# A change to a kernel

A Trainium2 kernel in Tile. Each change is traced through the code before it is run; then its result is given, and at the end why.

## The inputs

From the reference program:

~~~python
D_MODEL = 1024
BATCH = 1
SEQ = 1024
DEPTH = 1
DEC_BATCH = 8
DEC_SEQ = 4
PAST_LEN = 1024
PAGE_SIZE = 128
CHUNK = 128
A_GROUPS = 4
A_GROUP_DIM = 128
A_WIDTH = A_GROUPS * A_GROUP_DIM
HEAD_DIM = 64
KV_HEADS = 4
DIL_PAIRS = ((128, 1), (512, 4), (2048, 16))
N_DIL = len(DIL_PAIRS)
Q_HEADS = N_DIL * KV_HEADS
Q_W = Q_HEADS * HEAD_DIM
KV_W = KV_HEADS * HEAD_DIM
BAND = 128
MAX_WINDOW = 2048
C_WIDTH = 512
CONV_W = 3
D_FF = -(-(8 * D_MODEL) // (3 * 256)) * 256
EPS = 1e-6
SPLIT_SIZES = (A_WIDTH, A_WIDTH, Q_W, KV_W, KV_W, C_WIDTH, C_WIDTH, C_WIDTH, D_MODEL, D_MODEL, D_MODEL)
SPLIT_IDX = tuple(sum(SPLIT_SIZES[:i + 1]) for i in range(len(SPLIT_SIZES) - 1))
IN_W = sum(SPLIT_SIZES)
kernel_name = 'hybrid_gated_gmlp_dilated_conv_decoder_step'
_drawn_inputs = setup_inputs
def setup_inputs(seed: int = 0) -> dict:
    key = jax.random.key(seed)
    ks = jax.random.split(key, 24)
    f32 = jnp.float32
    def nrm(i, shape, scale):
        return jax.random.normal(ks[i], shape, f32) * scale
    win = min(MAX_WINDOW, PAST_LEN)
    return {
        'x_prompt': nrm(0, (BATCH, SEQ, D_MODEL), 1.0),
        'x_sample': nrm(1, (DEC_BATCH, DEC_SEQ, D_MODEL), 1.0),
        'cache_k_win': nrm(2, (DEPTH, DEC_BATCH, win, KV_HEADS, HEAD_DIM), 1.0),
        'cache_v_win': nrm(3, (DEPTH, DEC_BATCH, win, KV_HEADS, HEAD_DIM), 1.0),
        'state_conv': nrm(4, (DEPTH, DEC_BATCH, CONV_W - 1, C_WIDTH), 1.0),
        'g_pre_mix': 1.0 + nrm(5, (DEPTH, D_MODEL), 0.02),
        'g_post_mix': 1.0 + nrm(6, (DEPTH, D_MODEL), 0.02),
        'g_pre_ffn': 1.0 + nrm(7, (DEPTH, D_MODEL), 0.02),
        'g_post_ffn': 1.0 + nrm(8, (DEPTH, D_MODEL), 0.02),
        'w_in': nrm(9, (DEPTH, D_MODEL, IN_W), D_MODEL ** -0.5),
        'a_ln_g': 1.0 + nrm(10, (DEPTH, A_WIDTH), 0.02),
        'a_ln_b': nrm(11, (DEPTH, A_WIDTH), 0.02),
        'a_ws': nrm(12, (DEPTH, A_GROUPS, CHUNK, CHUNK), CHUNK ** -0.5),
        'a_bs': 1.0 + nrm(13, (DEPTH, A_GROUPS, CHUNK), 0.02),
        'c_conv_w': nrm(14, (DEPTH, CONV_W, C_WIDTH), CONV_W ** -0.5),
        'c_conv_b': nrm(15, (DEPTH, C_WIDTH), 0.02),
        'w_br_a': nrm(16, (DEPTH, A_WIDTH, D_MODEL), A_WIDTH ** -0.5),
        'w_br_b': nrm(17, (DEPTH, KV_W, D_MODEL), KV_W ** -0.5),
        'w_br_c': nrm(18, (DEPTH, C_WIDTH, D_MODEL), C_WIDTH ** -0.5),
        'b_gate': nrm(19, (DEPTH, 3 * D_MODEL), 0.02),
        'w_o': nrm(20, (DEPTH, D_MODEL, D_MODEL), D_MODEL ** -0.5),
        'w_ff_gate': nrm(21, (DEPTH, D_MODEL, D_FF), D_MODEL ** -0.5),
        'w_ff_up': nrm(22, (DEPTH, D_MODEL, D_FF), D_MODEL ** -0.5),
        'w_ff_down': nrm(23, (DEPTH, D_FF, D_MODEL), D_FF ** -0.5),
    }
def setup_inputs(seed=0):
    import zlib
    import numpy as np
    out = dict(_drawn_inputs(seed))
    spreads = {}
    factors = {'g_post_mix': 3.324,
     'g_pre_ffn': 3.443,
     'g_post_ffn': 56.138,
     'a_ln_g': 19.941,
     'a_ln_b': 20.26,
     'a_bs': 6.192,
     'c_conv_b': 4.378,
     'b_gate': 8.0}
    for name, (base, spread) in spreads.items():
        noise = np.random.default_rng([zlib.crc32(name.encode()), seed]).standard_normal(out[name].shape)
        drawn = base * np.exp(spread * noise) if base else spread * noise
        out[name] = jnp.asarray(drawn.astype(out[name].dtype))
    for name, factor in factors.items():
        out[name] = (out[name] * factor).astype(out[name].dtype)
    return out
~~~

## The kernel

This version passes the check below. Parts that the changes do not touch are left out, as marked.

~~~python
from contextlib import ExitStack, nullcontext
from itertools import chain
import concourse.bass as bass
import concourse.tile as tile
from concourse import mybir
from concourse._compat import with_exitstack
F32 = mybir.dt.float32
F32R = mybir.dt.float32r
AF = mybir.ActivationFunctionType
ALU = mybir.AluOpType
AX = mybir.AxisListType
P = 128
D = 1024
KD = D // P
TP = 1024
TS = 32
T = TP + TS
NB = 3
BW = T // NB
PB = (BW, BW, TP - 2 * BW)
LW = BW
QW = T // 4
QP = 288
H = 64
NKV = 4
AW = 512
FF = 2816
NF = FF // P
DIL = (1, 4, 16)
EPS = 1e-6
NEG = -1.0e30
REFETCH = 4
NKS = 672
SLOPES = [[2.0 ** (-8.0 * (g * NKV + h + 1) / 12.0) * DIL[g] for h in range(NKV)] for g in range(3)]
U_K, U_UA, U_Q, U_C, U_G = 0, 2, 6, 12, 24
U_BA, U_BC, U_BB = 48, 52, 56
U_O, U_FF = 58, 66
N_UNITS = U_FF + 2 * NF
NP = NF // 2
NC = (NP + 1) // 2
def _unit_order():
    n = [(u, False) for u in range(U_G)]
    n[U_UA + 1] = (U_UA + 1, True)
    n += [(u, False) for u in (U_G, U_G + 1, )]
    n += [(U_BA, False), (U_BB, False), (U_BA + 1, False), (U_BA + 2, False), (U_BB + 1, False), (U_BA + 3, False)]
    n += [(u, False) for u in range(U_BC, U_BC + 4)]
    n += [(U_O + f, f >= REFETCH) for f in range(KD)]
    n += [(U_O + f, False) for f in range(REFETCH)] * 3
    return n
@with_exitstack
def tile_decoder_step(ctx: ExitStack, tc: tile.TileContext, i, o):
    nc = tc.nc
    SB, PS = bass.MemoryType.SB, bass.MemoryType.PSUM
    cp = ctx.enter_context(tc.tile_pool(name="cp", bufs=1))
    up = ctx.enter_context(tc.tile_pool(name="up", bufs=32))
    wp = ctx.enter_context(tc.tile_pool(name="wp", bufs=3))
    sp = ctx.enter_context(tc.tile_pool(name="sp", bufs=2))
    front = ExitStack()
    vp = front.enter_context(tc.tile_pool(name="vp", bufs=3))
    banked = ExitStack()
    pp = banked.enter_context(tc.tile_pool(name="pp", bufs=2, space=PS))
    dp = ctx.enter_context(tc.tile_pool(name="dp", bufs=1, space=bass.MemoryType.DRAM))
    serial = [0]
    def nm(s):
        serial[0] += 1
        return f"{s}_{serial[0]}"
    def U(dt=F32, w=T):
        return up.tile([P, w], dt, tag="U", name=nm("U"))
    def V(dt=F32):
        return vp.tile([P, T], dt, tag="V", name=nm("V"))
    banks = {"mm": 2, "s": 4, "t": 1, "o": 1}
    turn = [0]
    def psum(tag=None):
        if tag is None:
            turn[0] += 1
            tag = ("mm", "s", "s")[turn[0] % 3]
        return pp.tile([P, 512], F32, tag=tag, name=nm(tag), bufs=banks[tag])
    def norm_bank():
        return psum("t")
    def const(name, shape, src=None, dt=F32):
        t = cp.tile(shape, dt, tag=name, name=name)
        if src is not None:
            fill(t, src)
        return t
    def small(shape, tag, bufs=2, dt=F32):
        return sp.tile(shape, dt, tag=tag, name=nm(tag), bufs=bufs)
    def tmp(tag="ta"):
        return small([P, 2 * QW], tag, 3)
    def claim(*tiles):
        for t in tiles:
            nc.gpsimd.memset(t[:, :1].bitcast(F32), 0.0)
    def split(x, hi, lo, eng=None):
        nc.scalar.copy(hi, x)
        (eng or nc.vector).tensor_tensor(out=lo, in0=x, in1=hi.bitcast(F32), op=ALU.subtract)
    as_written = [False]
    def matmul(*a, **k):
        ins = nc.tensor.matmul(*a, **k)
        return tc.keep_in_program_order(ins) if as_written[0] else ins
    def mm3(out, w, x, start, stop, onto=False):
        matmul(out, w[0], x[0], start=start, stop=False, skip_group_check=onto)
        matmul(out, w[0], x[1], start=False, stop=False, skip_group_check=onto)
        matmul(out, w[1], x[0], start=False, stop=stop, skip_group_check=onto)
    order = _unit_order()
    ready, fetched, pace = [], [0], [None]
    def load(n):
        raw = wp.tile([P, 1024], F32, tag="wr", name=nm("wr"), bufs=3)
        pace[0] = nc.sync.dma_start(out=raw, in_=i["w"][n])
        return raw
    def fill(out, in_):
        with tc.issue_after(pace[0].ins):
            nc.sync.dma_start(out=out, in_=in_)
    def fetch(n, spare=False, raw=None):
        raw = raw or load(n)
        if spare:
            kept = U_O <= n < U_O + REFETCH + 2
            hi, lo = (V(F32R) if kept else U(F32R))[:, :1024], (V(F32R) if n == U_O + REFETCH else U(F32R))[:, :1024]
        else:
            hi = wp.tile([P, 1024], F32R, tag="wh", name=nm("wh"), bufs=3)
            lo = wp.tile([P, 1024], F32R, tag="wl", name=nm("wl"), bufs=3)
        split(raw, hi, lo)
        return hi, lo
    def ahead(n):
        while len(ready) < n and fetched[0] < len(order):
            m, spare = order[fetched[0]]
            ready.append((m, fetch(m, spare)))
            fetched[0] += 1
    def unit(n, more=1):
        ahead(1 + more)
        m, halves = ready.pop(0)
        assert m == n, (m, n)
        return halves
    def bs(b):
        return slice(b * BW, (b + 1) * BW)
# ... lines 134 to 137 left out
    last = nc.scalar.activation(small([P, 12], "r4")[:, :4], ones[:, :4], AF.Square)
    def rstd(*sums, out=None, soon=True):
        w = sums[0].shape[-1]
        n = w // 32
        ps = norm_bank()
        with tc.high_priority() if soon else nullcontext():
            for q, s in enumerate(sums):
                matmul(ps[:, :w], ones, s, start=q == 0, stop=q == len(sums) - 1)
        t = tmp("tb")[:, :w]
        nc.vector.transpose(t, ps[:, :w])
        r = small([P, 12], "r4")[:, :n]
# ... lines 149 to 158 left out
    G_PM, G_QM, G_PF, G_QF, V_BG, V_CW, V_CB = 0, 8, 16, 24, 32, 56, 68
    def vec(off):
        return vecs[:, off : off + 1]
    h_hi = [U(F32R) for _ in range(KD)]
    h_lo = [U(F32R) for _ in range(KD)]
    def load_blk(src, parts=1, ts=None):
        ts = ts or [U() for _ in range(3)]
        for q in range(3):
            n = min(3, KD - 3 * q)
            step = n if parts == 1 else 1
            for c in range(0, n, step):
                nc.sync.dma_start(
                    out=ts[q][:, c * BW : (c + step) * BW], in_=src[:, 3 * q + c : 3 * q + c + step, :]
                )
        return ts
    def blk(ts, k):
        return ts[k // 3][:, (k % 3) * BW : (k % 3 + 1) * BW]
    def first_sums(xt):
        sums = []
        for q in range(2):
            ssum = small([P, LW], "ssum", 3)[:, :BW]
            for k in range(4 * q, 4 * q + 4):
                sq = ssum if k % 4 == 0 else tmp()[:, :BW]
                nc.scalar.activation(sq, blk(xt, k), AF.Square)
                if k % 4:
                    nc.vector.tensor_add(ssum, ssum, sq)
            sums.append(ssum)
        return sums
    def proj(w, b, ps):
        for k in range(KD):
            c = slice(k * P, (k + 1) * P)
            mm3(
                ps[:, :BW],
                (w[0][:, c], w[1][:, c]),
                (h_hi[k][:, bs(b)], h_lo[k][:, bs(b)]),
                k == 0,
                k == KD - 1,
            )
# ... lines 197 to 199 left out
    after = [last.ins]
    def then(f, *args):
        with tc.issue_after(after[0]):
            return f(*args)
    def scale_in(xt, k0, k1):
        for k in range(k0, k1):
            x, hi, lo = blk(xt, k), h_hi[k][:, bs(0)], h_lo[k][:, bs(0)]
            with tc.issue_after(after[0]):
                last = nc.scalar.activation(hi, x, AF.Copy, scale=vec(G_PM + k))
            after[0] = last.ins
            nc.vector.scalar_tensor_tensor(
                out=lo, in0=x, scalar=vec(G_PM + k), in1=hi.bitcast(F32), op0=ALU.mult, op1=ALU.subtract
            )
    def rows_norm(b, xt):
        rstd(*then(first_sums, xt), out=rb[:, bs(b)], soon=False)
    h_dram = dp.tile([P, KD, T], F32, tag="h_dram", name="h_dram")
    def normed(b, xt):
        for k in range(KD):
            x = blk(xt, k)
            nc.vector.scalar_tensor_tensor(
                out=x, in0=x, scalar=vec(G_PM + k), in1=rb[:, bs(b)], op0=ALU.mult, op1=ALU.mult
            )
            split(x, h_hi[k][:, bs(b)], h_lo[k][:, bs(b)])
# ... lines 223 to 230 left out
    raw = [wp.tile([P, 1024], F32, tag="wr", name=nm("wr"), bufs=3)]
# ... lines 232 to 237 left out
    w4 = [[wp.tile([P, 1024], F32R, tag=t, name=nm(t), bufs=3) for t in ("wh", "wl")]]
# ... lines 239 to 247 left out
    for b in range(NB):
        pss = [psum() for _ in range(4)]
        for f in range(2):
            proj(w4[f], b, pss[f])
# ... lines 252 to 258 left out
        for f in range(4):
            dst, ps = (kT[f] if f < 2 else uT[f - 2])[:, bs(b)], pss[f][:, :BW]
            if b == 0:
                nc.vector.tensor_tensor(out=dst, in0=ps, in1=rb[:, bs(0)], op=ALU.mult)
                ps = dst
            elif f < 2:
# ... lines 265 to 270 left out
    HV = (AW + 256) // 2
    def wv_half(c):
        wv = []
        for k2 in range(KD // 2):
            raw = wp.tile([P, 1024], F32, tag="wr", name=nm("wr"), bufs=3)
            nc.sync.dma_start(out=raw[:, : 2 * HV], in_=i["wv"][c, k2])
            hi, lo = U(F32R), U(F32R)
            split(raw[:, : 2 * HV], hi[:, : 2 * HV], lo[:, : 2 * HV])
            for q in range(2):
                wv.append((hi[:, q * HV : (q + 1) * HV], lo[:, q * HV : (q + 1) * HV]))
        return wv
    hs = wp.tile([P, 1024], F32R, tag="wh", name=nm("wh"), bufs=3)
# ... lines 283 to 289 left out
    v_dram = dp.tile([TP, 256], F32, tag="v_dram", name="v_dram")
    v_smp = const("v_smp", [TS, 256])
    gv = [U(F32, 1024) for _ in range(5)]
    def gvt(n):
        return gv[n // 2][:, (n % 2) * AW : (n % 2 + 1) * AW]
    mv = const("mv", [P, 9, 2])
    nc.vector.memset(mv, 1.0)
    def va_stats(n, rows):
        st = small([P, 6], "bst")
        nc.vector.bn_stats(out=st[:rows], in_=gvt(n)[:rows])
        nc.vector.bn_aggr(out=mv[:rows, n, :], in_=st[:rows])
# ... lines 301 to 356 left out
        fill=0.0,
# ... lines 358 to 365 left out
        fill=0.0,
# ... lines 367 to 389 left out
    outs = dp.tile([10, P, T], F32, tag="outs", name="outs")
# ... lines 391 to 404 left out
        ps = psum("s")
# ... lines 406 to 415 left out
    st_dram = dp.tile([TP, 3, 8], F32, tag="st_dram", name="st_dram")
    oT = [[None, None] for _ in range(3)]
    def regroup(dst, ps, g, b):
        d, n0, n = DIL[g], b * BW, PB[b]
        nc.vector.tensor_scalar(
            out=dst[:, :TP].rearrange("p (c a) -> p c a", c=d)[:, :, n0 // d : (n0 + n) // d],
            in0=ps[:, :n].rearrange("p (a c) -> p c a", c=d),
            scalar1=H ** -0.5,
            scalar2=None,
            op0=ALU.mult,
        )
# ... lines 427 to 446 left out
    for g in range(3):
# ... lines 448 to 475 left out
        for hp in range(2):
# ... lines 477 to 503 left out
            for n in range(8):
# ... lines 505 to 508 left out
                if n % 2 == 0:
                    pss = [psum("s"), psum("s")]
                pt = tmp()[:, :512].rearrange("p (h k) -> p h k", h=2)
                nmax = small([P, 2], "nmax", 4)
                for h in range(2):
                    hs_ = slice(h * 64, (h + 1) * 64)
                    ps = pss[h][:, (n % 2) * 256 : (n % 2) * 256 + nk * P]
                    nc.tensor.matmul(
                        ps,
                        qT[hs_, n * P : (n + 1) * P],
                        kg[hp][hs_, k0 : k0 + nk * P],
                        start=True,
                        stop=True,
                    )
                    nc.vector.tensor_tensor_reduce(
# ... lines 524 to 527 left out
                        scalar=-3.0e38,
                        op0=ALU.add,
                        op1=ALU.max,
                        accum_out=stg[:, n, hp * 2 + h : hp * 2 + h + 1],
                    )
                nc.vector.tensor_scalar(
                    out=nmax, in0=stg[:, n, hp * 2 : hp * 2 + 2], scalar1=-1.0, scalar2=None, op0=ALU.mult
                )
                for h in range(2):
# ... lines 537 to 543 left out
                    )
                tp = psum("t")
                for h in range(2):
                    for c in range(nk):
                        at = (h * nk + c) * P
                        last = nc.tensor.transpose(tp[:, at : at + P], pt[:, h, c * P : (c + 1) * P], ident)
                pT = tmp("tb")
                nc.vector.tensor_copy(pT[:, : 2 * nk * P], tp[:, : 2 * nk * P])
                late.append((n, nk, pT))
                if n % 2 and n > 1:
                    with tc.issue_after(last.ins):
                        for _ in range(2):
# ... lines 556 to 574 left out
    def sample_set(se):
        hp, bg = se // 2, se % 2
        msk = U()
        fill(msk[:, :NKS], i["maskS"][se])
        kv = [U() for _ in range(5)]
        for q in range(5):
            fill(kv[q][:, :1024], i["kv"][hp, bg, q])
        if se == 0:
            fill(hmask, i["hmask"])
        for _ in range(3):
            yield
        pa, pb = psum("s"), psum("s")
        rows = [slice(32 * j, 32 * j + 32) for j in range(4)]
        qb = [qs[:, hp, bg * 4 + j, :] for j in range(4)]
        for j, r in enumerate(rows):
            nc.tensor.matmul(
                pa[r, :512], qb[j], kv[j // 2][:, (j % 2) * 512 : (j % 2 + 1) * 512], start=True, stop=True
            )
        for j, r in enumerate(rows):
            nc.tensor.matmul(pb[r, :P], qb[j], kv[2][:, j * P : (j + 1) * P], start=True, stop=True)
        for j, r in enumerate(rows):
            nc.tensor.matmul(pb[r, P : P + TS], qb[j], kS[:, hp, :], start=True, stop=True)
        s = msk
        m0 = small([P, 1], "m0")
        m = stS[:, 0, se : se + 1]
        nc.vector.tensor_tensor_reduce(
            out=s[:, :512], in0=pa, in1=msk[:, :512], scale=1.0, scalar=-3.0e38,
            op0=ALU.add, op1=ALU.max, accum_out=m0,
        )
        nc.vector.tensor_tensor_reduce(
            out=s[:, 512:NKS], in0=pb[:, :160], in1=msk[:, 512:NKS], scale=1.0, scalar=m0,
            op0=ALU.add, op1=ALU.max, accum_out=m,
        )
        nm_ = small([P, 1], "nms")
        nc.vector.tensor_scalar(out=nm_, in0=m, scalar1=-1.0, scalar2=None, op0=ALU.mult)
        nc.scalar.activation(
            s[:, :NKS], s[:, :NKS], AF.Exp, bias=nm_, accum_out=stS[:, 1, se : se + 1]
        )
        yield
        pT = U()
        tp = psum("t")
        for c in range(4):
            nc.tensor.transpose(tp[:, c * P : (c + 1) * P], s[:, c * P : (c + 1) * P], ident)
        nc.vector.tensor_copy(pT[:, :512], tp)
        tp = psum("t")
        nc.tensor.transpose(tp[:, :P], s[:, 512:640], ident)
        nc.tensor.transpose(tp[:TS, P : 2 * P], s[:, 640:NKS], ident)
        nc.vector.tensor_copy(pT[:, 512:640], tp[:, :P])
        nc.vector.tensor_copy(pT[:TS, 640:768], tp[:TS, P : 2 * P])
        yield
        po = psum("o")
        for c in range(5):
            for j, r in enumerate(rows):
                m = j * 5 + c + 4
                vc = kv[2 + m // 8][:, (m % 8) * P : (m % 8 + 1) * P]
                nc.tensor.matmul(
                    po[r, :P], pT[:, c * P + 32 * j : c * P + 32 * j + 32], vc,
                    start=c == 0, stop=False,
                )
        for j, r in enumerate(rows):
            nc.tensor.matmul(
                po[r, :P], pT[:TS, 640 + 32 * j : 640 + 32 * j + 32], v_smp[:, hp * P : (hp + 1) * P],
                start=False, stop=True,
            )
        nc.scalar.copy(oS[:, se, :], po[:, :P])
        yield
    def branch_in(o0, nk, xs):
        ts = [U() for _ in range(nk)]
        for k, t in enumerate(ts):
            fill(t, outs[o0 + k])
        for t in ts:
            yield
            xs.append((U(F32R), U(F32R)))
            split(t, *xs[-1])
    def mix_groups():
# ... lines 650 to 666 left out
        for g in range(3):
            dst = den if g == 0 else dtmp
            nc.vector.tensor_tensor(out=dst, in0=rw[:, :, g * 4 : g * 4 + 4], in1=dn[g], op=ALU.mult)
            if g:
                nc.vector.tensor_add(den, den, dtmp)
        nc.vector.reciprocal(den, den)
        for g in range(3):
            s = rw[:, :, g * 4 : g * 4 + 4]
            nc.vector.tensor_tensor(out=s, in0=s, in1=den, op=ALU.mult)
        yield
        yield
        rT = U(F32R, TP)[:12], U(F32R, TP)[:12]
        for half in range(2):
            tp = psum("t")
            for n in range(4):
                nc.tensor.transpose(tp[:12, n * P : (n + 1) * P], rw[:, half * 4 + n, :], ident)
# ... lines 683 to 686 left out
        for hp in range(2):
            for g in range(3):
                for half in range(2):
                    ps = psum("s")
                    for q in range(2):
                        nc.tensor.matmul(
# ... lines 693 to 703 left out
                    if g == 0:
                        nc.vector.tensor_tensor(out=dst, in0=ps, in1=oT[0][hp][:, half * 512 : (half + 1) * 512], op=ALU.mult)
                    else:
                        t5 = tmp("tb")[:, :512]
                        nc.vector.tensor_tensor(
                            out=t5.rearrange("p (a c) -> p a c", c=d), in0=psv, in1=src, op=ALU.mult
                        )
                        nc.vector.tensor_add(dst, dst, t5)
                yield
            nc.scalar.dma_start(out=outs[4 + hp][:, :TP], in_=ob[hp][:, :TP])
    def sample_sum():
        tp = psum("t")
        nc.tensor.transpose(tp[:4, :P], stS[:, 0, :], ident)
        nc.tensor.transpose(tp[:4, P : 2 * P], stS[:, 1, :], ident)
        sT = tmp()[:4, : 2 * P]
        nc.vector.tensor_copy(sT, tp[:4, : 2 * P])
        mv4 = sT[:, :P].rearrange("p (j g x) -> p j g x", j=4, x=8)
# ... lines 721 to 724 left out
        nc.vector.tensor_tensor(out=mxs, in0=mxs, in1=mv4[:, :, 2, :], op=ALU.max)
        ws = tmp()[:4, :P]
        nc.vector.memset(ws, 0.0)
        wv4 = ws.rearrange("p (j g x) -> p j g x", j=4, x=8)
        for g in range(3):
            nc.vector.tensor_tensor(out=wv4[:, :, g, :], in0=mv4[:, :, g, :], in1=mxs, op=ALU.subtract)
        nc.scalar.activation(ws, ws, AF.Exp)
        dsum = small([4, 4, 8], "dsum", 1)
        dt2 = small([4, 4, 8], "dt2", 1)
        for g in range(3):
            dst = dsum if g == 0 else dt2
            nc.vector.tensor_tensor(out=dst, in0=wv4[:, :, g, :], in1=dv4[:, :, g, :], op=ALU.mult)
            if g:
                nc.vector.tensor_add(dsum, dsum, dt2)
        nc.vector.reciprocal(dsum, dsum)
        for g in range(3):
            nc.vector.tensor_tensor(out=wv4[:, :, g, :], in0=wv4[:, :, g, :], in1=dsum, op=ALU.mult)
        yield
        tp = psum("t")
        nc.tensor.transpose(tp[:, :4], ws, ident[:4, :4])
        rS = small([P, 4], "rS", 1)
        nc.vector.tensor_copy(rS, tp[:, :4])
        for hp in range(2):
            yield
            ps = psum("t")
            for bg in range(2):
                se = hp * 2 + bg
                nc.vector.scalar_tensor_tensor(
                    out=oS[:, se, :], in0=oS[:, se, :], scalar=rS[:, se : se + 1], in1=hmask, op0=ALU.mult, op1=ALU.mult
                )
                nc.tensor.matmul(ps[:, bg * 16 : bg * 16 + 16], oS[:, se, :], selS, start=True, stop=True)
            obs = small([P, TS], "obs")
            nc.scalar.copy(obs, ps[:, :TS])
            nc.scalar.dma_start(out=outs[4 + hp][:, TP:], in_=obs)
    cst = const("cst", [P, 4, 8, 2], i["cst"])
    convo = const("convo", [P, 4, 18])
    def conv(f, z, yb):
        zs = small([P, 8, 6], "zs")
        nc.vector.tensor_copy(zs[:, :, 0:2], cst[:, f])
        nc.vector.tensor_copy(zs[:, :, 2:6], z[:, TP:].rearrange("p (b t) -> p b t", t=4))
        nc.vector.tensor_copy(convo[:, f, 0:2], z[:, TP - 2 : TP])
        nc.vector.tensor_copy(convo[:, f, 2:18].rearrange("p (b t) -> p b t", t=2), zs[:, :, 4:6])
        yield
        y = V()
        cw = [vec(V_CW + 3 * f + t) for t in range(3)]
        cb_ = vec(V_CB + f)
        nc.vector.tensor_scalar(
            out=y[:, :TP], in0=z[:, :TP], scalar1=cw[2], scalar2=cb_, op0=ALU.mult, op1=ALU.add
        )
        ys = y[:, TP:].rearrange("p (b t) -> p b t", t=4)
        nc.vector.tensor_scalar(
            out=ys, in0=zs[:, :, 2:6], scalar1=cw[2], scalar2=cb_, op0=ALU.mult, op1=ALU.add
        )
        for s in (1, 2):
            nc.vector.scalar_tensor_tensor(
                out=y[:, s:TP], in0=z[:, : TP - s], scalar=cw[2 - s], in1=y[:, s:TP], op0=ALU.mult, op1=ALU.add
            )
            nc.vector.scalar_tensor_tensor(
                out=ys, in0=zs[:, :, 2 - s : 6 - s], scalar=cw[2 - s], in1=ys, op0=ALU.mult, op1=ALU.add
            )
            yield
        nc.vector.tensor_mul(y, y, yb)
        nc.scalar.dma_start(out=outs[6 + f], in_=y)
        if f == 3:
            nc.scalar.dma_start(out=o["conv"], in_=convo)
        yield
    attn = chain(mix_groups(), *(sample_set(se) for se in range(4)), sample_sum())
    taps = iter(())
    def tick():
        next(taps, None)
        next(attn, None)
    sets = [[None] * 8, [None] * 8]
    def qs_(q):
        return slice(q * QW, (q + 1) * QW)
    def put(n, x, s):
        hi, lo = U(F32R), U(F32R)
        split(x, hi, lo)
        sets[s][n] = [(hi[:, qs_(k)], lo[:, qs_(k)]) for k in range(4)]
    def halves(s, b11, b21, b12, b22):
        def sub(out, a, b):
            nc.vector.tensor_tensor(out=out, in0=a, in1=b, op=ALU.subtract)
        sub(b12, b12, b11)
        sub(b22, b22, b12)
        yield
        sub(b11, b22, b11)
        sub(b21, b21, b22)
        put(2, b22, s)
        yield
        put(3, b11, s)
        put(4, b12, s)
        yield
        put(5, b21, s)
        yield
    turns, wx = {"wr": 0, "wh": 0, "wl": 0}, None
    def ring(tag, dt=F32R):
        turns[tag] += wx is not None
        if turns[tag] % 4 == 1:
            return wx.tile([P, 1024], dt, tag=tag + "x", name=nm(tag), bufs=1)
        return wp.tile([P, 1024], dt, tag=tag, name=nm(tag), bufs=3)
    def pair():
        return pf.tile([P, 1024], F32, tag="pair", name=nm("pair"), bufs=4)
    def raw_unit(n):
        t = ring("wr", F32)
        pace[0] = nc.sync.dma_start(out=t, in_=i["w"][n])
        return t
    def halved(n0, n1, spare):
        r0, r1 = raw_unit(n0), raw_unit(n1)
        a, b = slice(0, 512), slice(512, 1024)
        out = {}
        def parts(n, x, tiles, c):
            hi, lo = tiles[0][:, c], tiles[1][:, c]
            split(x, hi, lo)
            out[n] = hi, lo
        def total(out, x, y, op):
            nc.vector.tensor_tensor(out=out, in0=x, in1=y, op=op)
        t = ring("wh"), ring("wl")
        parts(0, r0[:, a], t, a)
        s1 = tmp("tb")[:, :512]
        total(s1, r1[:, a], r1[:, b], ALU.add)
        total(r1[:, a], r0[:, a], r1[:, a], ALU.subtract)
        total(r0[:, a], s1, r0[:, a], ALU.subtract)
        parts(2, r0[:, a], t, b)
        t = ring("wh"), ring("wl")
        parts(1, r0[:, b], t, a)
        parts(3, r1[:, a], t, b)
        total(r0[:, b], r0[:, b], r0[:, a], ALU.subtract)
        h1 = spare(F32R)
        split(s1, h1[:, a], h1[:, b])
        out[4] = h1[:, a], h1[:, b]
        t = ring("wh"), ring("wl")
        parts(5, r1[:, b], t, a)
        parts(6, r0[:, b], t, b)
        return out
    def banks_for(ss):
        return psum() if len(ss) == 1 else pair()
    def product(ps, w, n, ss, start=True):
        for e, s in enumerate(ss):
            out = ps[:, e * 512 : e * 512 + QW]
            for k in range(4):
                c = slice(k * P, (k + 1) * P)
                mm3(out, (w[n][0][:, c], w[n][1][:, c]), sets[s][n][k], start and k == 0, k == 3, onto=not start)
    def by_set(x, ss):
        return x.rearrange("p (s h t) -> p s h t", s=2, h=2)[:, ss[0] : ss[0] + len(ss)]
    beside = [iter(())]
    def seven(w, ss, c11, c22, c21, c12):
        n = len(ss)
        def view(ps):
            return ps.rearrange("p (s t) -> p s t", s=n)[:, :, :QW]
        def e(tag):
            return tmp(tag).rearrange("p (s t) -> p s t", s=2)[:, :n]
        def add(out, ps, y):
            nc.vector.tensor_tensor(out=out, in0=view(ps), in1=y, op=ALU.add)
        p1, u2, u3 = e("ta"), e("tb"), e("ta")
        A, B = banks_for(ss), banks_for(ss)
        product(A, w, 0, ss)
        nc.scalar.copy(p1, view(A))
        next(beside[0], None)
        product(B, w, 2, ss)
        add(u2, B, p1)
        next(beside[0], None)
        product(A, w, 1, ss, start=False)
        c11(view(A))
        next(beside[0], None)
        C, E = banks_for(ss), banks_for(ss)
        product(C, w, 3, ss)
        add(u3, C, u2)
        product(E, w, 4, ss)
        t22 = c22(None)
        t22 = e("tb") if t22 is None else t22
        add(t22, E, u3)
        c22(t22)
        product(C, w, 5, ss, start=False)
        c21(view(C), u2)
        product(E, w, 6, ss, start=False)
        c12(view(E), u2, t22)
    def left(gen):
        for _ in gen:
            pass
    def quarters(s):
        ts = []
        for q in (2 * s, 2 * s + 1):
            for c in range(2):
                t = (V if q == 2 and c else U)()
                fill(t.rearrange("p (f t) -> p f t", f=4), h_dram[:, 4 * c : 4 * c + 4, qs_(q)])
                ts.append(t)
        return ts
    others = iter(())
    for f in range(4):
        z, yb = U(), U()
        for q, dst in enumerate((z, yb)):
            w = unit(U_C + 3 * f + q)
            for b in range(NB):
                ps = psum("mm")
                proj(w, b, ps)
                nc.scalar.copy(dst[:, bs(b)], ps[:, :BW])
                tick()
                if f == 3:
                    next(others, None)
        w = unit(U_C + 3 * f + 2)
        for b in range(NB):
            ps = psum("mm")
            proj(w, b, ps)
            nc.vector.tensor_tensor(out=z[:, bs(b)], in0=ps[:, :BW], in1=z[:, bs(b)], op=ALU.mult)
            tick()
        left(taps)
        taps = conv(f, z, yb)
        if f == 2:
            left(attn)
            others = halves(0, *quarters(0))
    left(others)
    sig_dram = dp.tile([24, P, T], F32, tag="sig_dram", name="sig_dram")
    def bias_of(u):
        return vec(V_BG + (u if u < 8 else u + 8 if u < 16 else u - 8))
    def sigmoid(out, ps, u):
        nc.scalar.activation(out, ps, AF.Sigmoid, bias=bias_of(u))
    for s in range(2):
        even, odd = qs_(2 * s), qs_(2 * s + 1)
        sets[s][0] = [(h_hi[k][:, even], h_lo[k][:, even]) for k in range(4)]
        sets[s][1] = [(h_hi[k][:, even], h_lo[k][:, even]) for k in range(4, KD)]
        sets[s][6] = [(h_hi[k][:, odd], h_lo[k][:, odd]) for k in range(4, KD)]
    as_written[0] = True
    for u in range(2):
        sig, w = V(), unit(U_G + u)
        for b in range(NB):
            ps = psum()
            proj(w, b, ps)
            sigmoid(sig[:, bs(b)], ps[:, :BW], u)
            if u == 0 and b == 0:
                left(taps)
                others = halves(1, *quarters(1))
            next(others, None)
        nc.scalar.dma_start(out=sig_dram[u], in_=sig)
    left(others)
    banked.close()
    mid = ExitStack()
    pf = mid.enter_context(tc.tile_pool(name="pf0", bufs=4, space=PS, reuse_waits="tile"))
    def gates(w, u, ss, a0, a1):
        v0, v1 = by_set(a0, ss), by_set(a1, ss)
        def add(out, ps, u2, u):
            nc.vector.tensor_tensor(out=out, in0=ps, in1=u2, op=ALU.add)
            sigmoid(out, out, u)
        def c22(t):
            if t is not None:
                sigmoid(t, t, u + 1)
            return v1[:, :, 1]
        seven(
            w, ss, lambda ps: sigmoid(v0[:, :, 0], ps, u), c22,
            lambda ps, u2: add(v1[:, :, 0], ps, u2, u + 1),
            lambda ps, u2, t: add(v0[:, :, 1], ps, u2, u),
        )
    for u in range(2, 24, 2):
        w = halved(U_G + u, U_G + u + 1, V)
        a0, a1 = V(), V()
        gates(w, u, (0, 1), a0, a1)
        nc.scalar.dma_start(out=sig_dram[u], in_=a0)
        nc.scalar.dma_start(out=sig_dram[u + 1], in_=a1)
    mid.close()
    banked = ExitStack()
    pp = banked.enter_context(tc.tile_pool(name="pp1", bufs=2, space=PS, reuse_waits="tile"))
    mg = []
    def gated(u):
        sig = V()
        fill(sig, sig_dram[u])
        return sig
    def merge(j, ts, sig, w, xs, first=False):
        ps = psum()[:, : ts.stop - ts.start]
        nk = len(xs)
        for k in range(nk):
            c = ((j % (KD // nk)) * nk + k) * P
            mm3(
                ps, (w[0][:, c : c + P], w[1][:, c : c + P]), (xs[k][0][:, ts], xs[k][1][:, ts]),
                k == 0, k == nk - 1,
            )
        dst, s = mg[j][:, ts], sig[:, ts]
        nc.vector.tensor_tensor(out=dst if first else s, in0=ps, in1=s, op=ALU.mult)
        if not first:
            nc.vector.tensor_add(dst, dst, s)
    xs_a, xs_b, xs_c = [], [], []
    coming = chain(branch_in(0, 4, xs_a), branch_in(4, 2, xs_b), branch_in(6, 4, xs_c))
    for _ in range(7):
        next(coming)
    for j in range(KD):
        sig_a, sig_b = gated(j), gated(16 + j)
        if j % 2 == 0:
            wa = unit(U_BA + j // 2)
        if j % 4 == 0:
            wb = unit(U_BB + j // 4)
        mg.append(U())
        for b in range(NB):
            merge(j, bs(b), sig_a, wa, xs_a, True)
        for b in range(NB):
            merge(j, bs(b), sig_b, wb, xs_b)
        next(coming, None)
    left(coming)
    def qblk(ts, k):
        return ts[k // 4][:, (k % 4) * QW : (k % 4 + 1) * QW]
    mx_hi, mx_lo = ([[U(F32R), U(F32R)] for _ in range(4)] for _ in range(2))
    for j in range(KD):
        sig = gated(8 + j)
        if j % 2 == 0:
            wbr = unit(U_BC + j // 2)
        if j < KD - 1:
            for b in range(NB):
                merge(j, bs(b), sig, wbr, xs_c)
        for q in range(4):
            if j == KD - 1:
                merge(j, qs_(q), sig, wbr, xs_c)
            split(mg[j][:, qs_(q)], qblk(mx_hi[q], j), qblk(mx_lo[q], j))
    x1_dram = dp.tile([P, KD, T], F32, tag="x1_dram", name="x1_dram")
    mixes, held, squares = [None] * 4, [], [None]
    def wo_mm(q, f0, f1):
        if f0 == 0:
            mixes[q] = [U(), U()], [U(), U()], tmp("tb")
            first = qblk(mixes[q - 1][0] if q else mx_hi[0], 0)[:, :1].bitcast(F32)
            for t in (*mixes[q][0], *mixes[q][1]):
                nc.scalar.copy(t[:, :1], first)
            for c in range(2):
                nc.sync.dma_start(out=mixes[q][1][c], in_=i["xQ"][q, c])
        mix, _, ssum = mixes[q]
        for f in range(f0, f1):
            if q == 0 or f < REFETCH:
                w = unit(U_O + f)
                if f >= REFETCH:
                    held.append(w)
            else:
                w = held[f - REFETCH]
            ps = psum()[:, :QW]
            for k in range(KD):
                c = slice(k * P, (k + 1) * P)
                mm3(ps, (w[0][:, c], w[1][:, c]), (qblk(mx_hi[q], k), qblk(mx_lo[q], k)), k == 0, k == KD - 1)
            nc.scalar.activation(qblk(mix, f), ps, AF.Copy, scale=vec(G_QM + f))
            if f % 2 == 0:
                squares[0] = tmp() if f else ssum
            sq = squares[0]
            nc.scalar.activation(sq[:, f % 2 * QW : (f % 2 + 1) * QW], ps, AF.Square)
            if f % 2 and f > 1:
                nc.vector.tensor_add(ssum, ssum, sq)
    def folded(s):
        nc.vector.tensor_add(s[:, :QW], s[:, :QW], s[:, QW:])
        return s[:, :QP]
    def by_token(x, r):
        v = x.rearrange("p (f t) -> p f t", f=4)
        nc.vector.tensor_tensor(out=v, in0=v, in1=r[:, :QW].unsqueeze(1).to_broadcast([P, 4, QW]), op=ALU.mult)
    def wo_norm(q):
        mix, x, ssum = mixes[q]
# ... lines 1070 to 1072 left out
        for c in range(2):
            by_token(mix[c], r)
            nc.vector.tensor_add(mix[c], mix[c], x[c])
            for h in range(2):
                sq = tmp() if s2 else tmp("tb")
                nc.scalar.activation(sq, mix[c][:, 2 * h * QW : 2 * (h + 1) * QW], AF.Square)
                if s2:
# ... lines 1080 to 1091 left out
        for c in range(2):
            v = x[c].rearrange("p (f t) -> p f t", f=4)
            nc.vector.tensor_tensor(
                out=v, in0=mix[c].rearrange("p (f t) -> p f t", f=4),
                in1=r[:, :QW].unsqueeze(1).to_broadcast([P, 4, QW]), op=ALU.mult,
            )
            for f in range(4 * c, 4 * c + 4):
# ... lines 1099 to 1101 left out
    def part(*gens):
        for g in gens:
            if next(g, 1) is None:
                return
    t_dram = dp.tile([7, NC, P, T], F32, tag="t_dram", name="t_dram")
    def gate_up(f, w, ss, a):
        av = by_set(a, ss)
        def up(ps, u2):
            t = tmp("ta").rearrange("p (s t) -> p s t", s=2)[:, : len(ss)]
            nc.vector.tensor_tensor(out=t, in0=ps, in1=u2, op=ALU.add)
            nc.vector.tensor_tensor(out=av[:, :, 0], in0=t, in1=av[:, :, 0], op=ALU.mult)
        def gate(ps, u2, t22):
            nc.vector.tensor_tensor(out=av[:, :, 1], in0=ps, in1=u2, op=ALU.add)
            nc.scalar.activation(av[:, :, 1], av[:, :, 1], AF.Silu)
            nc.vector.tensor_tensor(out=av[:, :, 1], in0=t22, in1=av[:, :, 1], op=ALU.mult)
        seven(w, ss, lambda ps: nc.scalar.activation(av[:, :, 0], ps, AF.Silu), lambda t: None, up, gate)
    def spill(f, a):
        p, v = f // 2, by_set(a, (0, 1))
        def out(n, x):
            at = t_dram[n, p // 2, :, p % 2 * 2 * QW : (p % 2 + 1) * 2 * QW]
            nc.scalar.dma_start(out=at.rearrange("p (s t) -> p s t", s=2), in_=x)
        def sub(n, x, y, z):
            nc.vector.tensor_tensor(out=x, in0=y, in1=z, op=ALU.subtract)
            out(n, x)
        if f % 2 == 0:
            out(0, v[:, :, 0])
            evens.append(v)
            return iter(())
        out(6, v[:, :, 1])
        out(1, v[:, :, 0])
        b11, b12, b21, b22 = *(evens[p][:, :, h] for h in range(2)), *(v[:, :, h] for h in range(2))
        def parts():
            sub(4, b12, b12, b11)
            sub(2, b22, b22, b12)
            yield
            sub(3, b11, b22, b11)
            sub(5, b21, b21, b22)
            yield
        return parts()
    evens = []
    DIRECT = 2
    todo = []
    def tock():
        for g in todo:
            if next(g, 1) is None:
                return
    for q in range(4):
# ... lines 1149 to 1155 left out
    def as_is(f):
        r = raw_unit(U_FF + f)
        hi = V(F32R)[:, :1024] if f > 1 else ring("wh")
        lo = V(F32R)[:, :1024] if f == 3 else ring("wl")
        split(r, hi, lo)
        return hi, lo
    def quarter(w, q, a):
        for half in range(2):
            ps = psum()[:, :QW]
            for k in range(KD):
                c = slice(k * P, (k + 1) * P)
                x = sets[q // 2][((0, 1), (7, 6))[q % 2][k // 4]][k % 4]
                mm3(ps, (w[half][0][:, c], w[half][1][:, c]), x, k == 0, k == KD - 1)
            if half:
                nc.vector.tensor_tensor(out=a[:, qs_(q)], in0=ps, in1=a[:, qs_(q)], op=ALU.mult)
            else:
                nc.scalar.activation(a[:, qs_(q)], ps, AF.Silu)
            tock()
    firsts = []
    todo.append(halves(0, *mixes[0][1], *mixes[1][1]))
    for f in range(DIRECT):
        w = as_is(2 * f), as_is(2 * f + 1)
# ... lines 1178 to 1181 left out
    for g in todo:
        for _ in g:
            pass
    todo = [halves(1, *mixes[2][1], *mixes[3][1])]
    w = halved(U_FF + 2 * DIRECT, U_FF + 2 * DIRECT + 1, U)
    for f, (v, a) in enumerate(firsts):
        quarter(v, 3, a)
# ... lines 1189 to 1192 left out
    gate_up(DIRECT, w, (0,), a)
    left(beside[0])
    gate_up(DIRECT, w, (1,), a)
    beside[0] = spill(DIRECT, a)
    front.close()
    banked.close()
    wx = ctx.enter_context(tc.tile_pool(name="wx", bufs=1, reuse_waits="tile"))
    mid = ExitStack()
    pf = mid.enter_context(tc.tile_pool(name="pf", bufs=4, space=PS, reuse_waits="tile"))
    s1_dram = dp.tile([NC, P, 1024], F32, tag="s1_dram", name="s1_dram")
    ORDER = (0, 1, 2, 3, 5, 4, 6)
    steps = [(n, c) for n in ORDER for c in range(NC)]
    a11, a12 = [None] * NC, [None] * NC
    def tiles_of(c):
        return min(2, NP - 2 * c)
    def coming_in(n, c):
        nk = tiles_of(c)
        t = U()
        nc.sync.dma_start(out=t[:, : nk * 2 * QW], in_=t_dram[n, c, :, : nk * 2 * QW])
        rs = []
        for src in {0: (0,), 1: (1,), 2: (2, 3), 3: (2,), 5: (3,), 4: (-1,), 6: ()}[n]:
            r = U() if n < 2 else ring("wr", F32)
            r = r[:, : nk * 512]
            nc.sync.dma_start(out=r, in_=(i["wd"][src] if src >= 0 else s1_dram)[c, :, : nk * 512])
            rs.append(r)
        return t[:, : nk * 2 * QW], rs
    def operands(n, c, t, rs):
        def total(out, x, y, op):
            nc.vector.tensor_tensor(out=out, in0=x, in1=y, op=op)
# ... lines 1222 to 1225 left out
        elif n == 2:
            s1, r = rs
            total(s1, s1, r, ALU.add)
            nc.scalar.dma_start(out=s1_dram[c, :, : s1.shape[1]], in_=s1)
            total(r, s1, a11[c], ALU.subtract)
# ... lines 1231 to 1239 left out
        if n == 1:
            total(r, r, a11[c], ALU.add)
        elif n == 4:
            total(a12[c], a12[c], r, ALU.subtract)
# ... lines 1244 to 1246 left out
    loads, made = {}, {}
    def prepare(m, ahead=4, ready=3):
        for e in range(m, min(m + ahead, len(steps))):
            if e not in loads:
                loads[e] = coming_in(*steps[e])
        for e in range(m, min(m + ready + (m > len(steps) - 5), len(steps))):
            if e not in made:
                made[e] = operands(*steps[e], *loads[e])
    def starting():
        prepare(0, 2, 0)
        yield
        prepare(0, 3, 1)
        yield
    for f in range(DIRECT + 1, NF):
        w = halved(U_FF + 2 * f, U_FF + 2 * f + 1, U)
        a = U()
        if f == NF - 1:
            beside[0] = chain(beside[0], starting())
        gate_up(f, w, (0, 1), a)
        left(beside[0])
        beside[0] = spill(f, a)
    left(beside[0])
    mid.close()
    pd = ctx.enter_context(tc.tile_pool(name="pd", bufs=1, space=PS, reuse_waits="tile"))
    def bank(j):
        return pd.tile([P, 512], F32, tag=f"bank{j}", name=nm("bank"), bufs=1)
    def onto_bank(j, n, c, ops):
        w, x = ops
        nk = tiles_of(c)
        fresh = n in (0, 2, 3, 4)
        for k in range(nk):
            cw = slice(k * 512 + j % 4 * P, k * 512 + (j % 4 + 1) * P)
            cx = slice(k * 2 * QW + j // 4 * QW, k * 2 * QW + (j // 4 + 1) * QW)
            mm3(
                banks8[j][:, :QW], (w[0][:, cw], w[1][:, cw]), (x[0][:, cx], x[1][:, cx]),
                fresh and c == 0 and k == 0, c == NC - 1 and k == nk - 1, onto=not fresh,
            )
    acc = [[None, None] for _ in range(4)]
    def part_of(q, c, f):
        if acc[q][c] is None:
            acc[q][c] = U()
        return acc[q][c][:, f * QW : (f + 1) * QW]
    def taken(j, n):
        s, f = j // 4, j % 4
        ps, u = banks8[j][:, :QW], part_of(2 * s + 1, 0, f)
        if n < 2:
            nc.scalar.copy(u if n == 0 else part_of(2 * s, 0, f), ps)
            return
        out = {2: u, 6: u, 5: part_of(2 * s, 1, f)}.get(n)
        if out is None:
            out = part_of(2 * s + 1, 1, f)
        nc.vector.tensor_tensor(out=out, in0=ps, in1=out if n in (2, 4, 6) else u, op=ALU.add)
# ... lines 1299 to 1333 left out
        at = p * NC
# ... lines 1335 to 1361 left out
_OUTS = {
# ... lines 1363 to 1422 left out
def cache_positions():
    return list(range(512, TP)) + [16 * m + r for r in range(4) for m in range(32)]
# ... lines 1425 to 1427 left out
    def cols(w, c0, n=P):
        k = w.shape[0] // P
        return w[:, c0 : c0 + n].reshape(k, P, n).transpose(1, 0, 2).reshape(P, k * n)
# ... lines 1431 to 1448 left out
    def fvec(v):
        return v.reshape(-1, P).T
# ... lines 1451 to 1478 left out
def kernel(**inputs):
# ... lines 1480 to 1486 left out
    for n, v in given.items():
        v = np.ascontiguousarray(v)
        arrays[f"in_{n}"] = v
        ins[n] = nc.dram_tensor(f"in_{n}", v.shape, mybir.dt.from_np(v.dtype), kind="ExternalInput").ap()
    for n, s in _OUTS.items():
        outs[n] = nc.dram_tensor(f"out_{n}", s, F32, kind="ExternalOutput").ap()
# ... lines 1493 to 1498 left out
    conv = r["out_conv"].transpose(2, 1, 0).reshape(18, 512)
# ... lines 1500 to 1512 left out
~~~

## The check

Each version is built for the chip and then run in the instruction-level simulator with its race detector on. The run must end, and the outputs must be finite and agree with the reference within bounds. A version can fail by a data race, a semaphore race, a deadlock, NaN or inf, wrong values, a read of memory that it has not written, or a refusal by the build. The simulator fills memory that was never written with NaN and refuses most reads of bytes that still belong to an earlier tile. Tile gives a tile its slot at its first write; tiles of one tag take their slots in the order in which the code first writes them, while other ready work may be reordered; a deadlock over slots is found when the kernel is built.

## Change 1, to the kernel above

~~~diff
--- before.py
+++ after.py
@@ -39,7 +39,7 @@
 NP = NF // 2
 NC = (NP + 1) // 2
 def _unit_order():
-    n = [(u, False) for u in range(U_G)]
+    n = [(u, False) for u in range(U_C + 6)]
     n[U_UA + 1] = (U_UA + 1, True)
     n += [(u, False) for u in (U_G, U_G + 1, )]
     n += [(U_BA, False), (U_BB, False), (U_BA + 1, False), (U_BA + 2, False), (U_BB + 1, False), (U_BA + 3, False)]
@@ -758,14 +758,14 @@
             nc.scalar.dma_start(out=outs[4 + hp][:, TP:], in_=obs)
     cst = const("cst", [P, 4, 8, 2], i["cst"])
     convo = const("convo", [P, 4, 18])
-    def conv(f, z, yb):
+    def conv(f, z, yb, room):
         zs = small([P, 8, 6], "zs")
         nc.vector.tensor_copy(zs[:, :, 0:2], cst[:, f])
         nc.vector.tensor_copy(zs[:, :, 2:6], z[:, TP:].rearrange("p (b t) -> p b t", t=4))
         nc.vector.tensor_copy(convo[:, f, 0:2], z[:, TP - 2 : TP])
         nc.vector.tensor_copy(convo[:, f, 2:18].rearrange("p (b t) -> p b t", t=2), zs[:, :, 4:6])
         yield
-        y = V()
+        y = room()
         cw = [vec(V_CW + 3 * f + t) for t in range(3)]
         cb_ = vec(V_CB + f)
         nc.vector.tensor_scalar(
@@ -792,6 +792,7 @@
     taps = iter(())
     def tick():
         next(taps, None)
+        next(attn, None)
         next(attn, None)
     sets = [[None] * 8, [None] * 8]
     def qs_(q):
@@ -855,8 +856,9 @@
         parts(5, r1[:, b], t, a)
         parts(6, r0[:, b], t, b)
         return out
+    paired = [False]
     def banks_for(ss):
-        return psum() if len(ss) == 1 else pair()
+        return psum() if len(ss) == 1 and not paired[0] else pair()
     def product(ps, w, n, ss, start=True):
         for e, s in enumerate(ss):
             out = ps[:, e * 512 : e * 512 + QW]
@@ -908,8 +910,9 @@
                 fill(t.rearrange("p (f t) -> p f t", f=4), h_dram[:, 4 * c : 4 * c + 4, qs_(q)])
                 ts.append(t)
         return ts
-    others = iter(())
-    for f in range(4):
+    def second():
+        yield from halves(1, *quarters(1))
+    for f in range(2):
         z, yb = U(), U()
         for q, dst in enumerate((z, yb)):
             w = unit(U_C + 3 * f + q)
@@ -918,8 +921,6 @@
                 proj(w, b, ps)
                 nc.scalar.copy(dst[:, bs(b)], ps[:, :BW])
                 tick()
-                if f == 3:
-                    next(others, None)
         w = unit(U_C + 3 * f + 2)
         for b in range(NB):
             ps = psum("mm")
@@ -927,11 +928,9 @@
             nc.vector.tensor_tensor(out=z[:, bs(b)], in0=ps[:, :BW], in1=z[:, bs(b)], op=ALU.mult)
             tick()
         left(taps)
-        taps = conv(f, z, yb)
-        if f == 2:
-            left(attn)
-            others = halves(0, *quarters(0))
-    left(others)
+        taps = conv(f, z, yb, V)
+    left(attn)
+    others = chain(halves(0, *quarters(0)), second())
     sig_dram = dp.tile([24, P, T], F32, tag="sig_dram", name="sig_dram")
     def bias_of(u):
         return vec(V_BG + (u if u < 8 else u + 8 if u < 16 else u - 8))
@@ -949,11 +948,12 @@
             ps = psum()
             proj(w, b, ps)
             sigmoid(sig[:, bs(b)], ps[:, :BW], u)
-            if u == 0 and b == 0:
-                left(taps)
-                others = halves(1, *quarters(1))
+            next(taps, None)
             next(others, None)
+            if b:
+                next(others, None)
         nc.scalar.dma_start(out=sig_dram[u], in_=sig)
+    left(taps)
     left(others)
     banked.close()
     mid = ExitStack()
@@ -972,6 +972,44 @@
             lambda ps, u2: add(v1[:, :, 0], ps, u2, u + 1),
             lambda ps, u2, t: add(v0[:, :, 1], ps, u2, u),
         )
+    conv_dram = dp.tile([4, P, T], F32, tag="conv_dram", name="conv_dram")
+    def plain(w, ss, a0, a1):
+        v0, v1 = by_set(a0, ss), by_set(a1, ss)
+        def add(out, ps, u2):
+            nc.vector.tensor_tensor(out=out, in0=ps, in1=u2, op=ALU.add)
+        seven(
+            w, ss, lambda ps: nc.scalar.copy(v0[:, :, 0], ps), lambda t: v1[:, :, 1],
+            lambda ps, u2: add(v1[:, :, 0], ps, u2),
+            lambda ps, u2, t: add(v0[:, :, 1], ps, u2),
+        )
+    def times(w, ss, a0, a1):
+        v0, v1 = by_set(a0, ss), by_set(a1, ss)
+        def mult(out, x):
+            nc.vector.tensor_tensor(out=out, in0=x, in1=out, op=ALU.mult)
+        def added(out, ps, u2):
+            t = tmp("ta").rearrange("p (s t) -> p s t", s=2)[:, : len(ss)]
+            nc.vector.tensor_tensor(out=t, in0=ps, in1=u2, op=ALU.add)
+            mult(out, t)
+        def c12(ps, u2, t22):
+            added(v0[:, :, 1], ps, u2)
+            mult(v1[:, :, 1], t22)
+        seven(
+            w, ss, lambda ps: mult(v0[:, :, 0], ps), lambda t: None,
+            lambda ps, u2: added(v1[:, :, 0], ps, u2), c12,
+        )
+    z = V(), V()
+    w = halved(U_C + 6, U_C + 9, V)
+    paired[0] = True
+    for s in range(2):
+        plain(w, (s,), *z)
+    paired[0] = False
+    times(halved(U_C + 8, U_C + 11, V), (0, 1), *z)
+    yb = V(), V()
+    for k in range(2):
+        nc.scalar.dma_start(out=conv_dram[k], in_=z[k])
+    plain(halved(U_C + 7, U_C + 10, V), (0, 1), *yb)
+    for k in range(2):
+        nc.scalar.dma_start(out=conv_dram[2 + k], in_=yb[k])
     for u in range(2, 24, 2):
         w = halved(U_G + u, U_G + u + 1, V)
         a0, a1 = V(), V()
@@ -1000,7 +1038,16 @@
         if not first:
             nc.vector.tensor_add(dst, dst, s)
     xs_a, xs_b, xs_c = [], [], []
-    coming = chain(branch_in(0, 4, xs_a), branch_in(4, 2, xs_b), branch_in(6, 4, xs_c))
+    coming = chain(
+        branch_in(0, 4, xs_a), branch_in(4, 2, xs_b), branch_in(6, 2, xs_c), iter((None,) * 3), branch_in(8, 2, xs_c)
+    )
+    def conv_late(k):
+        z, yb = U(), U()
+        fill(z, conv_dram[k])
+        fill(yb, conv_dram[2 + k])
+        yield
+        yield from conv(2 + k, z, yb, U)
+    taps = chain(conv_late(0), conv_late(1))
     for _ in range(7):
         next(coming)
     for j in range(KD):
@@ -1012,8 +1059,11 @@
         mg.append(U())
         for b in range(NB):
             merge(j, bs(b), sig_a, wa, xs_a, True)
+            next(taps, None)
         for b in range(NB):
             merge(j, bs(b), sig_b, wb, xs_b)
+        if j == 3:
+            left(taps)
         next(coming, None)
     left(coming)
     def qblk(ts, k):
~~~

### Trace

1. The hunks, in order.
 - `_unit_order`: the plain unit list stops at `U_C + 6`, so units 18 to 23 leave the queue.
 - `conv`: gains `room`, so `y` comes from tag V or tag U.
 - `tick`: advances `attn` twice.
 - `paired`, `banks_for`: a single set may take a `pair` PSUM tile.
 - `second`, loop `range(2)`, `others`: only f = 0 and 1 are projected here; `halves(1, ...)` is chained behind `halves(0, ...)`.
 - The `u` loop: `taps` and `others` are stepped inside it, `left(taps)` after it.
 - `conv_dram`, `plain`, `times` and their calls: units 18 to 23 go through `halved`/`seven`, touching tags wr, wh, wl, V, ta, tb, pair, and a new DRAM tile.
 - `coming`, `conv_late`, the merge loop: the last two convolutions run while merging, and outs[8] and outs[9] are read later.

2. Unit queue. Indices 0 to 17 are followed by 24, 25, then `(U_BA, False)`. The loop `for f in range(2)` asks for 12 to 17, then the `u` loop asks for 24 and 25. Does `assert m == n` hold? The pops come in exactly that order, so it does. `n[U_UA + 1]` is index 3 and still exists.

3. What stays queued after the `u` loop? `unit(n, more=1)` calls `ahead(2)`. At `unit(U_G)` `ready` becomes [24, 25], and 24 is popped. At `unit(U_G + 1)` `ready` is [25], so the loop fetches the next entry, 48 = U_BA, and pops 25. The entry is not spare, so `fetch` does `hi = wp.tile(... tag="wh", ... bufs=3)`, the same for "wl", and `split(raw, hi, lo)` writes both. Their readers are the `merge` calls with `wa`, far below. So one of three wh slots and one of three wl slots stay taken until the merge phase.

4. U and V slots around `others`. There are 32 U slots. `h_hi` and `h_lo` hold 16, the z and yb of conv(1) 2, and `quarters(0)` 4, together 22. Calls 2 to 4 of `others` add four pairs and free four sources, giving 26. Call 5 enters `second` and adds three U and one V, giving 29. `taps` reaches its final multiply and store on its fourth step, at u = 1, b = 0, before call 6 of `others`. With z and yb then released the count is 27, and the remaining puts end at 32. For V: sig 0, y and the quarter's V fill three slots; sig 1 takes a slot once sig 0's store is done, and that store needs nothing later. This closes without a cycle.

5. Are the sets complete for the new products? `sets[s][0]`, `[1]`, `[6]` are views of h; `[2]` to `[5]` come from `put`, and `left(others)` finishes both sets before `banked.close()`. The four roles in `plain` match `gates`: c11 to `v0[:, :, 0]`, c22 to `v1[:, :, 1]`, c21 to `v1[:, :, 0]`, c12 to `v0[:, :, 1]`. For `lambda t: v1[:, :, 1]` the first call returns the target and the second result is unused. With one set, `by_set(a, (1,))` slices index 1. Values and coverage are right.

6. PSUM for `paired`. A `pair` tile is [P, 1024] F32, two banks; four of them fill eight banks. `view(ps)` with n = 1 gives a 1024-wide row cut to `:QW` = 264 columns, and `product` writes `0 : QW`. Shapes agree. `psum()` would use the closed `pp`, so `paired` is needed and does its work.

7. Weight slots of the first `halved(U_C + 6, U_C + 9, V)`. `wx` is None, so `turns[tag]` stays 0, `0 % 4 == 1` is false, and each `ring("wh")` is a wp tile with bufs=3. Three wh tiles are first written in code order: t1 (parts 0 and 2), t2 (parts 1 and 3), t3 (parts 5 and 6). With U_BA in one slot, t1 and t2 take the other two. Where does t3 go? It must wait until U_BA, t1 or t2 is released.

8. How this works with `ss = (0, 1)`. In `seven` the products run 0, 2, 1, 3, 4, 5, 6, and each covers both sets before the next. After products 0 and 2, t1 has no more readers, so t3 gets its slot before product 5 needs it. The gates loop therefore survives on two slots.

9. The new call is different: `for s in range(2): plain(w, (s,), *z)`. The readers of t1 are products 0 and 2 of s = 0 and also products 0 and 2 of s = 1. The readers of t2 are products 1 and 3 of both. Neither is released before the second `plain` has run its matmuls. Product 5 of s = 0 reads t3.

10. Could the scheduler run products 0 and 2 of s = 1 ahead of product 5 of s = 0? `as_written[0] = True` was set before the `u` loop and is not cleared in the printed lines up to here. All these matmuls go through `mm3` and `matmul`, which return `tc.keep_in_program_order(ins)`. So the s = 1 products stay behind product 6 of s = 0. The ring closes: t3's first write waits for t1's release; that waits for s = 1 product 2; that stands behind s = 0 product 5; that waits for t3.

11. Can another slot open? U_BA's tiles have their first writes before t1's in code order, so they hold slots first, and their readers are in `merge`, whose matmuls stand later in the same order. The two `u` loop weights are released before this, and even with them gone only three slots exist. The existing single-set use, `gate_up(DIRECT, w, (0,), a)`, comes after the unit list is consumed, so there t1, t2 and t3 can own all three slots. That difference explains why that split works, and this one does not get the same room. The wl tag has the same ring.

12. V in the new block. h1 of the first `halved`, z[0] and z[1] fill three slots; h1 of the second follows the first's product 4. yb tiles are first written in the last `plain`, after z's stores are traced. No additional cycle.

13. Late convolutions. `coming` takes 7 steps, then one per j: j = 0 and 1 finish the splits for outs[6] and outs[7] and enter the three Nones, and j = 4 begins `branch_in(8, 2)`. `left(taps)` runs at j = 3, so the stores to outs[8] and outs[9] are traced first. `conv_dram[0..3]` is written in full by four stores before the fills. This place is sound.

14. Weighing. Numbers, PSUM shapes, DRAM order, U and V hold. The one fault is the cycle over wh and wl slots between t3 and the second single-set pass. It follows from code order and the pinned matmul order, on every schedule, and would be met when the kernel is built. The forecast is a deadlock.

Verdict before the run: it deadlocks (chance of passing: 6 in 100).

### Result

The version deadlocked.

~~~text
DeadlockException: Deadlock detected!
Tile wr_706_4523 (needed by I-4524, InstDMACopy from kernel.py::829) is waiting for a slot of tag 'wr' of pool 'wp' (bufs=3); all of that tag's slots are held by wr_681_4295, wr_682_4297, wr_705_4521.
Tile wh_689_4319 (needed by I-4321, InstTensorCopy from kernel.py::93) is waiting for a slot of tag 'wh' of pool 'wp' (bufs=3); all of that tag's slots are held by wh_666_4185, wh_683_4299, wh_686_4309.
If the tiles on a line above must be live at the same time, raise bufs= for their tag or give some of them another tag.
  line 1543, in kernel: with tile.TileContext(nc) as tc:
~~~

## Trying a fix

Steps 3 and 7 to 10 found it: `wh_689` is t3, and `wh_666`, `wh_683`, `wh_686` are U_BA, t1, t2. The wr line follows: `wr_681` and `wr_682` await t3's splits. A repair must withhold U_BA's early fetch, which frees wh and wl alike.

~~~diff
--- before.py
+++ after.py
@@ -944,5 +944,5 @@
     as_written[0] = True
     for u in range(2):
-        sig, w = V(), unit(U_G + u)
+        sig, w = V(), unit(U_G + u, 1 - u)
         for b in range(NB):
             ps = psum()
~~~

At u = 1 `ahead(1)` fetches nothing new, so t1, t2 and t3 own all three slots of wh and wl. At j = 0 `unit(U_BA)` refills `ready` to two, as before, so the merge phase keeps its three live weights. PSUM pairs, ta, tb and V close without a cycle. U peaks below 32 during the late convolutions. What remains is a fault in the new products or convolutions that the build failure hid, which seems small. Chance of passing: 86 in 100.

The patched version passed the check.

The pass confirms that U_BA's early fetch closed the ring, and no second fault shows; the U and V counts were not tested alone. The patched version was not run on a chip. The patch cures the fault for the check: three slots now serve three tiles. It gives up fetching U_BA ahead of the gates: in code order its load and split now stand at `unit(U_BA)`. The single-set split stays, and no other place needs mending. The words "A repair must withhold U_BA's early fetch" claim too much: by the reasoning of step 8, one `plain` call with both sets would also release t1 before t3 is needed.

## Why change 1 failed

Two rules decide it together: a tile waiting for a slot cannot be written until some holder's last access, here a matmul's read, is done, and `keep_in_program_order` keeps the matmuls that read these tiles in code order once `as_written[0] = True`.

Before the change U_BA was held during the `gates` calls too. Those took both sets together, so the first weight tile was released before the third was needed.

On a chip. The build stops while the instructions are being ordered, so no program exists and nothing reaches a chip.

The trace in hindsight. Steps 7 to 10 decided the verdict and hold.

Step 11's wl ring is not named in the message, and the trace did not mention the wr queue behind the blocked splits. Steps 4, 12 and 13 found no fault, and the patched version shows none there. Step 4's U count assumes that no U tile from the left-out lines is still live, and step 11's consumed unit list rests on calls of `wo_mm` that are left out.

To carry over. When a loop over sets is split into passes that reuse the same weight tiles under pinned matmul order, count the tag's slots, less one for each prefetched tile whose last reader stands after the passes. Check that each tile the first pass needs can be written before the second pass frees any.
